# A change to a kernel

A Trainium2 kernel in raw Bass for eight cores. Each change is traced through the code before it is run; then its result is given, and at the end why.

## The inputs

From the reference program:

~~~python
D_MODEL = 1024
BATCH = 16
SEQ = 2048
DEPTH = 1
RW_HEADS = 8
RW_HEAD_DIM = 64
RW_DIM = RW_HEADS * RW_HEAD_DIM
W_LORA = 64
A_LORA = 64
G_LORA = 128
GN_EPS = 64e-5
MLA_HEADS = 8
QK_NOPE = 64
QK_ROPE = 32
V_HEAD = 64
Q_LORA = 384
KV_LORA = 256
ROPE_THETA = 10000.0
Q_BLOCK = 128
N_GROUPS = 4
EXPERTS_PER_GROUP = 8
N_EXPERTS = N_GROUPS * EXPERTS_PER_GROUP
TOP_K = 2
D_EXPERT = 256
EXPERT_BLOCK = 256
NORM_EPS = 1e-6
RW_COLS = 3 * RW_DIM + W_LORA + A_LORA + G_LORA
MLA_COLS = Q_LORA + KV_LORA + QK_ROPE
GATE_COLS = 2 * D_MODEL
IN_COLS = RW_COLS + MLA_COLS + GATE_COLS
def setup_inputs(seed: int = 0) -> dict:
    key = jax.random.key(seed)
    ks = jax.random.split(key, 32)
    f32 = jnp.float32
    def nrm(k, shape, scale):
        return jax.random.normal(k, shape, f32) * scale
    L, D = DEPTH, D_MODEL
    x = jax.random.normal(ks[0], (BATCH, SEQ, D), f32)
    offsets = jax.random.randint(ks[1], (BATCH, 1), 0, 1024, dtype=jnp.int32)
    positions = offsets + jnp.arange(SEQ, dtype=jnp.int32)[None, :]
    return {
        "x": x,
        "positions": positions,
        "mix_norm_g": 1.0 + nrm(ks[2], (L, D), 0.02),
        "w_in": nrm(ks[3], (L, D, IN_COLS), D ** -0.5),
        "rw_mu": jax.random.uniform(ks[4], (L, RW_COLS), f32),
        "rw_w0": jax.random.uniform(ks[5], (L, RW_DIM), f32, -6.0, -1.0),
        "rw_w_up": nrm(ks[6], (L, W_LORA, RW_DIM), 0.1 * W_LORA ** -0.5),
        "rw_a0": nrm(ks[7], (L, RW_DIM), 0.1),
        "rw_a_up": nrm(ks[8], (L, A_LORA, RW_DIM), 0.5 * A_LORA ** -0.5),
        "rw_g_up": nrm(ks[9], (L, G_LORA, RW_DIM), G_LORA ** -0.5),
        "rw_k_k": 0.85 + nrm(ks[10], (L, RW_DIM), 0.02),
        "rw_k_a": 1.0 + nrm(ks[11], (L, RW_DIM), 0.02),
        "rw_r_k": nrm(ks[12], (L, RW_HEADS, RW_HEAD_DIM), 0.1),
        "rw_gn_w": 1.0 + nrm(ks[13], (L, RW_DIM), 0.02),
        "rw_gn_b": nrm(ks[14], (L, RW_DIM), 0.02),
        "mla_g_qa": 1.0 + nrm(ks[15], (L, Q_LORA), 0.02),
        "mla_w_q_up": nrm(ks[16], (L, Q_LORA, MLA_HEADS * (QK_NOPE + QK_ROPE)), Q_LORA ** -0.5),
        "mla_g_kva": 1.0 + nrm(ks[17], (L, KV_LORA), 0.02),
        "mla_w_kv_up": nrm(ks[18], (L, KV_LORA, MLA_HEADS * (QK_NOPE + V_HEAD)), KV_LORA ** -0.5),
        "w_branch_rw": nrm(ks[19], (L, RW_DIM, D), RW_DIM ** -0.5),
        "w_branch_mla": nrm(ks[20], (L, MLA_HEADS * V_HEAD, D), (MLA_HEADS * V_HEAD) ** -0.5),
        "w_out": nrm(ks[21], (L, D, D), D ** -0.5),
        "ffn_norm_g": 1.0 + nrm(ks[22], (L, D), 0.02),
        "moe_w_group": nrm(ks[23], (L, D, N_GROUPS), D ** -0.5),
        "moe_b_group": nrm(ks[24], (L, N_GROUPS), 0.01),
        "moe_w_router": nrm(ks[25], (L, D, N_EXPERTS), D ** -0.5),
        "moe_b_router": nrm(ks[26], (L, N_EXPERTS), 0.01),
        "moe_w_gu": nrm(ks[27], (L, N_EXPERTS, D, 2 * D_EXPERT), D ** -0.5),
        "moe_w_down": nrm(ks[28], (L, N_EXPERTS, D_EXPERT, D), D_EXPERT ** -0.5),
        "final_norm_g": 1.0 + nrm(ks[29], (D,), 0.02),
    }
~~~

## The kernel

This version passes the check below. Parts that the changes do not touch are left out, as marked.

~~~python
import math
import numpy as np
import concourse.bass as bass
import concourse.mybir as mybir
from concourse.bass_utils import run_bass_kernel_spmd
from contextlib import ExitStack
F32 = mybir.dt.float32
BF16 = mybir.dt.bfloat16
I32 = mybir.dt.int32
ALU = mybir.AluOpType
AF = mybir.ActivationFunctionType
AX = mybir.AxisListType
NB = 2
T = 2048
D = 1024
# ... lines 16 to 24 left out
CAP = T * NB
# ... lines 26 to 28 left out
NXG = 6
ATT_SCALE = 1.0 / math.sqrt(96.0)
LOGW_C = -math.exp(-0.5)
def _consts():
# ... lines 33 to 62 left out
    c["ecap"] = np.tile((np.arange(32, dtype=np.float32) * CAP)[None, :], (128, 1))
# ... lines 64 to 147 left out
    def inc(self, name, *steps):
        return self._step(name, 1, steps)
    def dma(self, name, *steps):
        return self._step(name, 16, steps)
    def at(self, *step):
        if step in self.value:
            name, v = self.value[step]
        else:
            name, v = self.known.get(step, ("unknown", 1))
        return self._get(name), v
# ... lines 158 to 161 left out
    def take(self, key):
        self.place[key] = len(self.order)
        self.order.append(key)
        return self.bank(key)
    def bank(self, key):
        return self.banks[self.place[key] % len(self.banks)]
# ... lines 168 to 170 left out
class Mem:
    def __init__(self, nc, tag, lo, hi):
        self.nc, self.tag, self.at, self.hi = nc, tag, lo, hi
    def new(self, name, cols, dt):
        size = cols * (2 if dt == BF16 else 4)
        t = self.nc.alloc_sbuf_tensor_at(f"{self.tag}_{name}", [128, cols], dt, offset=self.at)
        self.at += (size + 31) // 32 * 32
        assert self.at <= self.hi, (self.tag, name, self.at, self.hi)
        return t
class Kernel:
    def __init__(self, known):
# ... lines 182 to 184 left out
        self.T = Ticks(nc, st, known)
# ... lines 186 to 191 left out
        self.h2s = nc.dram_tensor("h2s", [NB * T, D], BF16, kind="Internal").ap()
        self.x1s = nc.dram_tensor("x1s", [NB * T, D], F32, kind="Internal").ap()
# ... lines 194 to 196 left out
        self.bank = [st.enter_context(nc.psum_tensor(f"ps{i}", [128, 512], F32)) for i in range(8)]
        self.win = self.wd["w_in"].rearrange("(c p) n -> p c n", p=128)
        self.place()
    def place(self):
        nc = self.nc
        m = Mem(nc, "c", 16512, 49152)
        self.c = {n: m.new(n, _CONST_SHAPES[n][1], F32) for n in CONST_NAMES if n not in ("mask_ai", "mask_sl")}
        self.pv = {n: m.new(n, W_SHAPES[n][1], F32) for n in PV_NAMES}
# ... lines 205 to 210 left out
        self.tiny = m.new("tiny", 1, F32)
        self.gneps = m.new("gneps", 1, F32)
        self.omm = m.new("omm", 14, F32)
# ... lines 214 to 222 stand in the diff
        self.W12 = m.new("W12", 64, F32)
        self.TID = m.new("TID", 32, I32)
        self.ZI = m.new("ZI", 128, I32)
        self.EQ = m.new("EQ", 2048, BF16)
        self.SD = m.new("SD", 64, I32)
        self.brt = m.new("brt", 36, F32)
        self.ssq = m.new("ssq", 32, F32)
        self.rs = m.new("rs", 32, F32)
        self.eps = m.new("eps", 1, F32)
        lo, hi = m.at, 229344
        m = Mem(nc, "i", lo, hi)
        self.c.update({n: m.new(n, _CONST_SHAPES[n][1], F32) for n in ("mask_ai", "mask_sl")})
        m = Mem(nc, "p", lo, hi)
# ... lines 236 to 251 left out
        self.lw, self.L, self.E3, self.sq, self.ki, self.KK, self.aa, self.bv, self.tk, self.rk = (
            m.new(n, 512, F32) for n in ("lw", "L", "E3", "sq", "ki", "KK", "aa", "bv", "tk", "rk"))
# ... lines 254 to 279 left out
        mla0 = m.at
# ... lines 281 to 296 left out
        m = Mem(nc, "g", mla0, hi)
        self.MT = m.new("MT", 8 * T, BF16)
        self.wg = [[m.new(f"wg{k}_{i}", 1024, BF16) for i in range(2)] for k in range(2)]
        self.wbr = [m.new(f"wbr{i}", 512, BF16) for i in range(2)]
        self.wbm = [m.new(f"wbm{i}", 1024, BF16) for i in range(2)]
# ... lines 302 to 314 stand in the diff
        self.XT = [m.new(f"XT{i}", D, BF16) for i in range(4)]
        self.h = [m.new(f"h{i}", 256, BF16) for i in range(2)]
        self.HT = [m.new(f"HT{i}", 256, BF16) for i in range(2)]
        self.e_t = [m.new(f"t{i}", 256, F32) for i in range(2)]
        self.e_u = [m.new(f"u{i}", 256, F32) for i in range(2)]
        self.Y = [m.new(f"Y{i}", D, BF16) for i in range(4)]
        self.pl = m.new("pl", 1024, F32)
# ... lines 322 to 341 left out
        self.R_all = Ring("all", B)
# ... lines 343 to 390 left out
    def sp(self, e):
        self.sp_setup(e)
        for n, (b, s) in enumerate(self.STAGES):
# ... lines 394 to 396 left out
            e.drain().then_inc(*self.T.inc("end_sp", ("end", "sp", n)))
    def none(self, e, b):
        pass
    def sp_setup(self, e):
        dma = self.T.dma
        for n in CONST_NAMES:
            e.dma_start(out=self.c[n][:], in_=self.cd[n]).then_inc(*dma("consts"))
        for n in PV_NAMES:
            e.dma_start(out=self.pv[n][:], in_=self.wd[n]).then_inc(*dma("consts"))
        e.dma_start(out=self.TID[:], in_=self.tokid).then_inc(*dma("consts"))
        e.dma_start(out=self.brt[:], in_=self.wd["b_rt"].partition_broadcast(128)).then_inc(*dma("consts", ("consts",)))
# ... lines 408 to 414 left out
    def dve_setup(self, v):
        inc, at, c = self.T.inc, self.T.at, self.c
        v.memset(self.ZI[:], 0).then_inc(*inc("setup_dve", ("zi",)))
        v.memset(self.eps[:], 1e-6)
        v.memset(self.tiny[:], 1e-24)
        v.memset(self.gneps[:], 64e-5)
        v.memset(self.MS[:], 0.0)
# ... lines 422 to 427 stand in the diff
        v.tensor_copy(out=self.id2[:], in_=c["half_id"][:])
        v.tensor_scalar_add(out=self.cen[:], in0=c["half_id"][:], scalar1=-1.0 / 64.0)
        v.tensor_scalar(out=self.omm[:], in0=self.pv["pv_mu"][:], scalar1=-1.0, scalar2=1.0, op0=ALU.mult, op1=ALU.add)
        rw = self.pv["pv_rw"]
        v.tensor_scalar_mul(out=self.rwdv[:, 0:8], in0=rw[:, 0:8], scalar1=0.5)
        v.tensor_scalar_mul(out=self.rwdv[:, 8:12], in0=rw[:, 12:16], scalar1=-1.0).then_inc(*inc("setup_dve", ("setup",)))
    def sp_norm(self, e, b):
        for i in range(16):
            g = b * 16 + i
            if i >= 3:
                e.wait_ge(*self.T.at("hb", g - 3))
            e.dma_start(out=self.a_x[i % 3][:], in_=self.x[g * 128:(g + 1) * 128, :]).then_inc(*self.T.dma(f"x_in{i % 3}", ("x", g)))
    def act_norm(self, e, b):
        inc, at = self.T.inc, self.T.at
        if b == 0:
            e.wait_ge(*at("setup"))
        for i in range(16):
# ... lines 445 to 447 left out
            e.activation(out=self.a_sq[:], in_=self.a_x[i % 3][:], func=AF.Square, accum_out=self.ssq[:, i:i + 1]).then_inc(*inc("norm_act", ("ssq", g)))
            e.wait_ge(*at("ssq", g))
            e.activation(out=r, in_=self.ssq[:, i:i + 1], func=AF.Ln, scale=1.0 / D, bias=self.eps[:, 0:1]).then_inc(*inc("norm_act", ("lnx", g)))
            e.wait_ge(*at("lnx", g))
            e.activation(out=r, in_=r, func=AF.Exp, scale=-0.5).then_inc(*inc("norm_act", ("rsx", g)))
    def dve_norm(self, v, b):
        inc, at = self.T.inc, self.T.at
        hTv = self.hT[:].rearrange("p (c t) -> p c t", c=8)
        g1 = self.pv["pv_g1"]
        for i in range(17):
            if i < 16:
# ... lines 459 to 462 left out
                v.tensor_scalar_mul(out=self.a_hb[i % 2][:], in0=self.a_x[i % 3][:], scalar1=self.rs[:, i:i + 1]).then_inc(*inc("norm_dve", ("hb", g)))
            if i > 0:
# ... lines 465 to 468 left out
                v.tensor_tensor(out=hTv[:, :, j * 128:(j + 1) * 128], in0=pt, in1=g1[:].unsqueeze(2).broadcast_to([128, 8, 128]),
                                op=ALU.mult).then_inc(*inc("norm_dve", ("hT", g), ("free", "all", ("xt", g))))
    def pe_norm(self, e, b):
        inc, at = self.T.inc, self.T.at
        for i in range(16):
            g = b * 16 + i
            pt = self.take(e, self.R_all, ("xt", g))
            ptv = pt[:].bitcast(BF16).rearrange("p (c t) -> p c t", c=8)
# ... lines 477 to 480 left out
    def take(self, e, ring, key):
        pt = ring.take(key)
        old = ring.before(key)
        if old is not None:
            e.wait_ge(*self.T.at("free", ring.name, old))
        return pt
    def rounds(self):
        for G in range(-12, 24 * 9 + 8):
# ... lines 489 to 499 left out
        inc, dma, at, c = self.T.inc, self.T.dma, self.T.at, self.c
# ... lines 501 to 585 left out
    def pe_rwkv(self, e, b):
        inc, at, R, RY = self.T.inc, self.T.at, self.R_m, self.R_y
# ... lines 588 to 608 left out
        for front, level, chain, ys, post in self.rounds():
# ... lines 610 to 653 left out
            if chain is not None:
                q, c, sub = chain
# ... lines 656 to 658 left out
                if sub == 0:
# ... lines 660 to 665 left out
                    for h in range(2):
# ... lines 667 to 669 left out
                        hs = slice(h * 64, h * 64 + 64)
# ... lines 671 to 675 left out
                if sub == 1:
# ... lines 677 to 679 left out
                    for h in range(2):
                        hs = slice(h * 64, h * 64 + 64)
# ... lines 682 to 694 left out
            if front is not None:
# ... lines 696 to 699 left out
                sl = slice(tt * 512, (tt + 1) * 512)
# ... lines 701 to 706 left out
                if h == 0 and o in (-12, -11):
# ... lines 708 to 711 left out
                    for x in (o + 12,):
                        hs = slice((hp + x) * 128, (hp + x + 1) * 128)
# ... lines 714 to 789 left out
        inc, at, R, RY = self.T.inc, self.T.at, self.R_m, self.R_y
# ... lines 791 to 900 left out
        inc, at, R, RY = self.T.inc, self.T.at, self.R_m, self.R_y
# ... lines 902 to 1064 left out
        dma, at = self.T.dma, self.T.at
# ... lines 1066 to 1070 left out
    def pe_lat(self, e, b):
        inc, at, R = self.T.inc, self.T.at, self.R_all
        hTv = self.hT[:].rearrange("p (c t) -> p c t", c=8)
        ckv = self.CKVN[:].rearrange("p (k t) -> p k t", k=2)
        for which, n, w in ((0, 3, "w_cq"), (1, 2, "w_ckv")):
            e.wait_ge(*at(w, b))
            wl = self.wlat[which][:, 0:n * 1024].rearrange("p (c n) -> p c n", c=8)
            for tt in range(4):
                sl = slice(tt * 512, (tt + 1) * 512)
# ... lines 1080 to 1107 left out
        inc, at, R = self.T.inc, self.T.at, self.R_all
# ... lines 1109 to 1140 left out
    def dve_lat(self, v, b):
        inc, at, R = self.T.inc, self.T.at, self.R_all
# ... lines 1143 to 1182 left out
        for tt in range(4):
            sl = slice(tt * 512, (tt + 1) * 512)
# ... lines 1185 to 1213 left out
        dma, at = self.T.dma, self.T.at
# ... lines 1215 to 1220 left out
    def pe_attn(self, e, b):
        inc, at = self.T.inc, self.T.at
# ... lines 1223 to 1225 left out
        ones = self.c["allones"]
        for kind, h, qt, *rest in self.attn_order():
            if kind == "qk":
                tt = qt
                sl = slice(tt * 512, (tt + 1) * 512)
# ... lines 1231 to 1260 left out
        inc, at = self.T.inc, self.T.at
# ... lines 1262 to 1283 left out
    def dve_attn(self, v, b):
        inc, at = self.T.inc, self.T.at
        TAB = self.TAB[:].rearrange("p (k t) -> p k t", k=3)
        yv = self.yml[:].rearrange("p (c t) -> p c t", c=8)
        for kind, h, qt, *rest in self.attn_order():
            if kind == "qk":
                tt = qt
                sl = slice(tt * 512, (tt + 1) * 512)
# ... lines 1292 to 1312 left out
        dma, at = self.T.dma, self.T.at
# ... lines 1314 to 1323 left out
    def pe_gate(self, e, b):
        inc, at, R = self.T.inc, self.T.at, self.R_all
# ... lines 1326 to 1328 left out
        for j in range(8):
            p = j % 2
            e.wait_ge(*at("w_gate", b, j))
            for tt in range(4):
                sl = slice(tt * 512, (tt + 1) * 512)
# ... lines 1334 to 1349 left out
    def act_gate(self, e, b):
        inc, at, R = self.T.inc, self.T.at, self.R_all
        MTv = self.MT[:].rearrange("p (c t) -> p c t", c=8)
        def half(n):
            j, tt = n // 4, n % 4
            e.wait_ge(*at("gs", b, n))
            e.activation(out=MTv[:, j, tt * 512:(tt + 1) * 512], in_=self.g_t[0][n % 2][:], func=AF.Copy, scale=0.5).then_inc(*inc("gate_act", ("MT", b, n)))
        for n in range(32):
            j, tt = n // 4, n % 4
            for k in range(2):
# ... lines 1360 to 1362 left out
                e.activation(out=self.g_t[k][n % 2][:], in_=R.bank(("g", k, b, j, tt))[:, :], func=AF.Tanh, scale=0.5).then_inc(*inc("gate_act", ("th", k, b, n), ("free", "all", ("g", k, b, j, tt))))
# ... lines 1364 to 1366 left out
    def dve_gate(self, v, b):
        inc, at, R = self.T.inc, self.T.at, self.R_all
        for n in range(32):
            j, tt = n // 4, n % 4
            for k in range(2):
# ... lines 1372 to 1374 left out
                v.scalar_tensor_tensor(out=t[:], in0=t[:], scalar=1.0, in1=R.bank((("b1", "b2")[k], b, j, tt))[:, :], op0=ALU.add, op1=ALU.mult).then_inc(
                    *inc("gate_dve", ("gmix", k, b, n), ("free", "all", (("b1", "b2")[k], b, j, tt))))
            v.wait_ge(*at("gmix", 1, b, n))
            v.tensor_tensor(out=self.g_t[0][n % 2][:], in0=self.g_t[0][n % 2][:], in1=self.g_t[1][n % 2][:], op=ALU.add).then_inc(*inc("gate_dve", ("gs", b, n)))
    def sp_out(self, e, b):
# ... lines 1380 to 1409 stand in the diff
                    pt = self.take(e, R, ("wo", g, half))
# ... lines 1411 to 1548 stand in the diff
        dma, at = self.T.dma, self.T.at
        for g in range(6):
            e.dma_start(out=self.XA[g][:], in_=self.x1s[g * 128:(g + 1) * 128, :]).then_inc(*dma(f"xa_in{g}", ("xa", g)))
        for s in range(NSLOT):
            i = self.slot(s)
# ... lines 1554 to 1558 left out
    def pool_experts(self, e, b):
        dma, at = self.T.dma, self.T.at
        last_w = e.to_reg(4095)
        e.wait_ge(*at("tok", 63))
        e.wait_ge(*at("TR"))
        e.indirect_dma_start(out=self.TB[:], out_offset=None, in_=self.tokd.rearrange("(r t) o -> r (t o)", t=128),
                             in_offset=bass.IndirectOffsetOnAxis(ap=self.TR[:, 0:1], axis=0)).then_inc(*dma("tok_rows", ("TB",)))
# ... lines 1566 to 1568 left out
        for s in range(NSLOT):
            i = self.slot(s)
            if s >= NXG:
                e.wait_ge(*at("xgt", s - NXG))
            e.indirect_dma_start(out=self.XG[s % NXG][:], out_offset=None, in_=self.h2s[:, :],
                                 in_offset=bass.IndirectOffsetOnAxis(ap=self.XI[:, i:i + 1], axis=0)).then_inc(*dma(f"x_gather{s % NXG}", ("XG", s)))
            if s >= LANES:
                e.wait_ge(*at("py", s - LANES, 1))
            e.indirect_dma_start(out=self.W[s % LANES][:], out_offset=None, in_=self.wbf[:, :], in_offset=bass.IndirectOffsetOnAxis(ap=self.WI[:, i:i + 1], axis=0),
                                 bounds_check=last_w, oob_is_err=False).then_inc(*dma(f"w_gather{s % LANES}", ("W", s)))
    def pe_experts(self, e, b):
# ... lines 1580 to 1587 stand in the diff
        pt = self.take(e, self.R_xt, ("TBt",))
        e.wait_ge(*at("TBf"))
        e.transpose(out=pt[:, 0:128], in_=self.TBf[:], identity=self.c["ident"][:]).then_inc(*inc("exp_pe", ("TBt",)))
        def tokens(s):
            pt = self.take(e, self.R_xt, ("xgt", s))[:].bitcast(BF16).rearrange("p (c t) -> p c t", c=8)
            e.wait_ge(*at("XG", s))
            for c in range(8):
                ins = e.transpose(out=pt[:, c, :], in_=self.XG[s % NXG][:, c * 128:(c + 1) * 128], identity=self.idb[:])
            ins.then_inc(*inc("exp_pe", ("xgt", s)))
        def up(s):
# ... lines 1598 to 1604 left out
            ins.then_inc(*inc("exp_pe", ("gu", s)))
# ... lines 1606 to 1610 left out
        for s in range(NSLOT):
# ... lines 1612 to 1617 left out
            ins.then_inc(*inc("exp_pe", ("hTs", s)))
# ... lines 1619 to 1622 left out
            for half in range(2):
# ... lines 1624 to 1626 left out
                ins.then_inc(*inc("exp_pe", ("py", s, half)))
    def act_experts(self, e, b):
        inc, at = self.T.inc, self.T.at
# ... lines 1630 to 1653 left out
    def dve_plan(self, v):
        inc, at, c = self.T.inc, self.T.at, self.c
        own, nb, en, ct, po, pc = c["own"], self.nb, self.en, self.ct, self.po, self.pc
        v.wait_ge(*at("cnt"))
        v.tensor_copy(out=ct[:], in_=self.R_ht.bank(("cnt",))[:, 0:32]).then_inc(*inc("plan_dve", ("ct",), ("free", "ht", ("cnt",))))
# ... lines 1659 to 1662 left out
        v.reduce_sum(out=nb[:], in_=self.pl[:].rearrange("p (x j) -> p x j", x=32), axis=AX.X).then_inc(*inc("plan_dve", ("nb",)))
        v.wait_ge(*at("nb"))
        v.tensor_tensor_scan(out=en[:], data0=c["allones"][:, 0:32], data1=nb[:], initial=0.0, op0=ALU.mult, op1=ALU.add).then_inc(*inc("plan_dve", ("en",)))
# ... lines 1666 to 1671 left out
        v.reduce_sum(out=pc[:, 0:3], in_=po[:, 0:96].rearrange("p (k x) -> p k x", k=3), axis=AX.X).then_inc(*inc("plan_dve", ("red",)))
# ... lines 1673 to 1685 left out
        v.tensor_scalar(out=self.dg[:], in0=c["ident"][:, 0:96], scalar1=pc[:, 9:10], scalar2=None, op0=ALU.mult).then_inc(*inc("plan_dve", ("dg",)))
# ... lines 1687 to 1694 left out
        v.scalar_tensor_tensor(out=po[:, 192:224], in0=po[:, 160:192], scalar=128.0, in1=c["ecap"][:], op0=ALU.mult, op1=ALU.subtract).then_inc(*inc("plan_dve", ("bs",)))
        v.wait_ge(*at("bs"))
        spv = self.sp_[:].rearrange("p (n x) -> p n x", n=64)
        v.tensor_tensor(out=spv, in0=self.EQ[:].rearrange("p (n x) -> p n x", n=64), in1=po[:, 192:224].unsqueeze(1).broadcast_to([128, 64, 32]), op=ALU.mult).then_inc(*inc("plan_dve", ("spd",)))
        v.wait_ge(*at("spd"))
        v.reduce_sum(out=self.sb[:], in_=spv, axis=AX.X).then_inc(*inc("plan_dve", ("sbd",)))
# ... lines 1701 to 1703 left out
        inc, at = self.T.inc, self.T.at
# ... lines 1705 to 1725 left out
            v.tensor_copy(out=self.Y[s % 4][:, 512:1024], in_=self.R_py.bank(("py", s, 1))[:, :]).then_inc(*inc("exp_dve", ("Y1", s), ("free", "py", ("py", s, 1))))
    def sp_final(self, e, b):
        dma, at = self.T.dma, self.T.at
# ... lines 1729 to 1736 left out
    def pool_final(self, e, b):
        for n in range(64):
            if n >= 8:
                e.wait_ge(*self.T.at("add", n - 8))
            e.indirect_dma_start(out=self.YK[n % 8][:], out_offset=None, in_=self.ysd[:, :],
                                 in_offset=bass.IndirectOffsetOnAxis(ap=self.SD[:, n:n + 1], axis=0)).then_inc(*self.T.dma(f"y_gather{n % 8}", ("yk", n)))
    def act_final(self, e, b):
        inc, at = self.T.inc, self.T.at
# ... lines 1745 to 1753 left out
        inc, at = self.T.inc, self.T.at
# ... lines 1755 to 1799 left out
~~~

## The check

Each version is built for the chip and then run in the instruction-level simulator with its race detector on. The run must end, and the outputs must be finite and agree with the reference within bounds. A version can fail by a data race, a semaphore race, a deadlock, NaN or inf, wrong values, a read of memory that it has not written, or a refusal by the build. The simulator fills memory that was never written with NaN and refuses most reads of bytes that still belong to an earlier tile.

## Change 1, to the kernel above

~~~diff
--- before.py
+++ after.py
@@ -214,9 +214,8 @@
         self.rwdv = m.new("rwdv", 12, F32)
         self.waup = m.new("waup", 512, BF16)
         self.gup = m.new("gup", 512, BF16)
-        self.LG = m.new("LG", 36, F32)
-        self.R8 = m.new("R8", 192, F32)
-        self.MM = m.new("MM", 32, F32)
+        self.sub = m.new("sub", 128, BF16)
+        self.onb = m.new("onb", 128, BF16)
         self.MS = m.new("MS", 32, F32)
         self.SRf = m.new("SRf", 64, F32)
         self.SR = m.new("SR", 64, I32)
@@ -302,13 +301,22 @@
         self.g_t = [[m.new(f"t{k}_{i}", 512, F32) for i in range(2)] for k in range(2)]
         self.wo = m.new("wo", 8 * D, BF16)
         self.wrt = m.new("wrt", 288, F32)
-        self.g_x = [m.new(f"x{i}", D, F32) for i in range(2)]
-        self.g_acc = [m.new(f"acc{i}", D, F32) for i in range(2)]
-        self.g_h2 = m.new("h2", D, F32)
-        self.g_h2T = m.new("h2T", D, F32)
+        self.g_sq = m.new("sq", D, BF16)
+        m = Mem(nc, "o", lo, mla0)
+        self.g_x = [m.new(f"x{i}", D, F32) for i in range(3)]
+        self.g_acc = [m.new(f"acc{i}", D, F32) for i in range(4)]
+        self.g_xT = [m.new(f"xT{i}", 4096, F32) for i in range(2)]
         self.g_gf = m.new("gff", D, F32)
-        self.g_hb = [m.new(f"hb{i}", D, BF16) for i in range(2)]
-        self.g_sq = m.new("sq", D, BF16)
+        self.g_hb = [m.new(f"hb{i}", D, BF16) for i in range(3)]
+        self.g_lT = m.new("lT", 512, F32)
+        self.g_LG = m.new("LG", 144, F32)
+        self.g_r = m.new("r", 104, F32)
+        self.g_m4 = m.new("m4", 16, F32)
+        self.g_m32 = m.new("m32", 128, F32)
+        self.g_mt = m.new("mt", 128, F32)
+        self.g_f, self.g_eq, self.g_sc, self.g_cs, self.g_sl = (m.new(n, 128, F32) for n in ("f", "eq", "sc", "cs", "sl"))
+        self.g_MM, self.g_ex = (m.new(n, 128, BF16) for n in ("MM", "ex"))
+        self.g_sp = m.new("sp", 256, F32)
         m = Mem(nc, "e", lo, hi)
         self.W = [m.new(f"W{i}", 6144, BF16) for i in range(LANES)]
         self.XG = [m.new(f"XG{i}", D, BF16) for i in range(NXG)]
@@ -422,6 +430,8 @@
         v.wait_ge(*at("consts"))
         v.tensor_copy(out=self.idb[:], in_=c["ident"][:])
         v.tensor_copy(out=self.mask2[:, 0:128], in_=c["mask_su"][:])
+        v.tensor_copy(out=self.sub[:], in_=c["mask_su"][:])
+        v.tensor_copy(out=self.onb[:], in_=c["allones"][:])
         v.tensor_copy(out=self.mask2[:, 128:256], in_=c["mask_iu"][:])
         v.tensor_copy(out=self.mask_ai[:], in_=c["mask_ai"][:])
         v.tensor_copy(out=self.mask_sl[:], in_=c["mask_sl"][:])
@@ -1380,30 +1390,32 @@
         dma, at = self.T.dma, self.T.at
         e.dma_start(out=self.wrt[:].rearrange("p (c n) -> p c n", c=8), in_=self.wd["w_rt"].rearrange("(c p) n -> p c n", p=128)).then_inc(*dma("w_rt", ("w_rt", b)))
         e.dma_start(out=self.g_gf[:], in_=self.wd["g_ffn"].partition_broadcast(128)).then_inc(*dma("g_ffn", ("g_ffn", b)))
-        for i in range(18):
+        for i in range(19):
             if i < 16:
                 g = b * 16 + i
-                if i >= 2:
-                    e.wait_ge(*at("acc", g - 2))
-                e.dma_start(out=self.g_x[i % 2][:], in_=self.x[g * 128:(g + 1) * 128, :]).then_inc(*dma(f"x_again{i % 2}", ("xx", g)))
-            if 1 <= i < 17:
-                g = b * 16 + i - 1
+                if i >= 3:
+                    e.wait_ge(*at("acc", g - 3))
+                e.dma_start(out=self.g_x[i % 3][:], in_=self.x[g * 128:(g + 1) * 128, :]).then_inc(*dma(f"x_again{i % 3}", ("xx", g)))
+            if 2 <= i < 18:
+                g = b * 16 + i - 2
                 e.wait_ge(*at("acc", g))
-                e.dma_start(out=self.x1s[g * 128:(g + 1) * 128, :], in_=self.g_acc[(i - 1) % 2][:]).then_inc(*dma(f"x1_out{(i - 1) % 2}", ("x1", g)))
+                e.dma_start(out=self.x1s[g * 128:(g + 1) * 128, :], in_=self.g_acc[(i - 2) % 4][:]).then_inc(*dma(f"x1_out{(i - 2) % 4}", ("x1", g)))
+            if i >= 3:
+                g = b * 16 + i - 3
                 e.wait_ge(*at("h2b", g))
-                e.dma_start(out=self.h2s[g * 128:(g + 1) * 128, :], in_=self.g_hb[(i - 1) % 2][:]).then_inc(*dma(f"h2_out{(i - 1) % 2}", ("h2s", g)))
-        for i in (14, 15):
-            g = b * 16 + i
-            e.wait_ge(*at("x1", g))
-            e.wait_ge(*at("h2s", g))
+                e.dma_start(out=self.h2s[g * 128:(g + 1) * 128, :], in_=self.g_hb[(i - 3) % 3][:]).then_inc(*dma(f"h2_out{(i - 3) % 3}", ("h2s", g)))
+        for i in range(12, 16):
+            e.wait_ge(*at("x1", b * 16 + i))
+        for i in range(13, 16):
+            e.wait_ge(*at("h2s", b * 16 + i))
     def pe_out(self, e, b):
         inc, at, R = self.T.inc, self.T.at, self.R_all
         MTv = self.MT[:].rearrange("p (c t) -> p c t", c=8)
         wov = self.wo[:].rearrange("p (c n) -> p c n", c=8)
-        h2T = self.g_h2T[:].rearrange("p (c t) -> p c t", c=8)
         wrt = self.wrt[:].rearrange("p (c n) -> p c n", c=8)
+        ident = self.c["ident"]
         e.wait_ge(*at("w_out", b))
-        for i in range(17):
+        for i in range(21):
             if i < 16:
                 g = b * 16 + i
                 for half in range(2):
@@ -1411,138 +1423,217 @@
                     for c in range(8):
                         ins = e.matmul(out=pt[:, :], lhsT=MTv[:, c, i * 128:(i + 1) * 128], rhs=wov[:, c, half * 512:(half + 1) * 512], start=c == 0, stop=c == 7)
                     ins.then_inc(*inc("out_pe", ("wo", g, half)))
-            if i > 0:
+            if 1 <= i < 17:
                 g = b * 16 + i - 1
-                e.wait_ge(*at("h2", g))
+                e.wait_ge(*at("acc", g))
                 for k in range(2):
-                    pt = self.take(e, R, ("h2T", g, k))
+                    pt = self.take(e, R, ("x1T", g, k))
                     for q in range(4):
                         c = k * 4 + q
-                        ins = e.transpose(out=pt[:, q * 128:(q + 1) * 128], in_=self.g_h2[:, c * 128:(c + 1) * 128], identity=self.c["ident"][:])
-                    ins.then_inc(*inc("out_pe", ("h2T", g, k)))
-                if i == 1:
-                    e.wait_ge(*at("w_rt", b))
-                e.wait_ge(*at("h2Ts", g))
-                pl = self.take(e, R, ("lg", g))
-                for c in range(8):
-                    ins = e.matmul(out=pl[:, 0:36], lhsT=h2T[:, c, :], rhs=wrt[:, c, :], start=c == 0, stop=c == 7)
-                ins.then_inc(*inc("out_pe", ("lg", g)))
-                pR = self.take(e, R, ("rank", g))
-                e.wait_ge(*at("MM", g))
-                e.matmul(out=pR[:, 0:32], lhsT=self.c["allones"][:], rhs=self.MS[:], start=True, stop=False)
-                e.matmul(out=pR[:, 0:32], lhsT=self.c["mask_su"][:], rhs=self.MM[:], start=False, stop=True).then_inc(*inc("out_pe", ("rank", g)))
+                        ins = e.transpose(out=pt[:, q * 128:(q + 1) * 128], in_=self.g_acc[(i - 1) % 4][:, c * 128:(c + 1) * 128], identity=ident[:])
+                    ins.then_inc(*inc("out_pe", ("x1T", g, k)))
+            if i >= 5 and (i - 5) % 4 == 0 and i < 21:
+                q = (i - 5) // 4
+                if q < 4:
+                    G = b * 4 + q
+                    xT = self.g_xT[q % 2][:].rearrange("p (c t) -> p c t", c=8)
+                    pt = self.take(e, R, ("lgT", G))
+                    if q == 0:
+                        e.wait_ge(*at("wrtg", b))
+                    e.wait_ge(*at("x1Tc", b * 16 + 4 * q + 3, 1))
+                    for c in range(8):
+                        ins = e.matmul(out=pt[0:36, :], lhsT=wrt[:, c, :], rhs=xT[:, c, :], start=c == 0, stop=c == 7)
+                    ins.then_inc(*inc("out_pe", ("lgT", G)))
+            if i >= 6 and (i - 6) % 4 == 0:
+                G = b * 4 + (i - 6) // 4
+                pt = self.take(e, R, ("lg", G))
+                e.wait_ge(*at("lgTc", G))
+                for t in range(4):
+                    ins = e.transpose(out=pt[:, t * 36:(t + 1) * 36], in_=self.g_lT[0:36, t * 128:(t + 1) * 128], identity=ident[0:36, 0:36])
+                ins.then_inc(*inc("out_pe", ("lg", G)))
+            if i >= 8 and (i - 8) % 4 == 0:
+                G = b * 4 + (i - 8) // 4
+                pt = self.take(e, R, ("rank", G))
+                e.wait_ge(*at("ex", G))
+                ptv = pt[:, 0:128].rearrange("p (t x) -> p t x", t=4)
+                e.matmul(out=ptv, lhsT=self.onb[:], rhs=self.g_ex[:].rearrange("p (x t) -> p t x", t=4), start=True, stop=False)
+                e.matmul(out=ptv, lhsT=self.sub[:], rhs=self.g_MM[:].rearrange("p (x t) -> p t x", t=4), start=False, stop=True).then_inc(*inc("out_pe", ("rank", G)))
     def act_out(self, e, b):
-        inc, at = self.T.inc, self.T.at
-        r8 = self.R8
-        for i in range(17):
+        inc, at, R = self.T.inc, self.T.at, self.R_all
+        for i in range(20):
             if i < 16:
                 g = b * 16 + i
                 r = self.rs[:, i:i + 1]
                 e.wait_ge(*at("acc", g))
-                e.activation(out=self.g_sq[:], in_=self.g_acc[i % 2][:], func=AF.Square, accum_out=self.ssq[:, i:i + 1]).then_inc(*inc("out_act", ("ss2", g)))
+                e.activation(out=self.g_sq[:], in_=self.g_acc[i % 4][:], func=AF.Square, accum_out=self.ssq[:, i:i + 1]).then_inc(*inc("out_act", ("ss2", g)))
                 e.wait_ge(*at("ss2", g))
                 e.activation(out=r, in_=self.ssq[:, i:i + 1], func=AF.Ln, scale=1.0 / D, bias=self.eps[:, 0:1]).then_inc(*inc("out_act", ("ln2", g)))
                 e.wait_ge(*at("ln2", g))
                 e.activation(out=r, in_=r, func=AF.Exp, scale=-0.5).then_inc(*inc("out_act", ("rs2", g)))
-            if i > 0:
+            if i >= 8 and (i - 8) % 4 == 0:
+                G = b * 4 + (i - 8) // 4
+                e.wait_ge(*at("gsh", G))
+                e.activation(out=self.g_r[:, 48:64], in_=self.g_r[:, 32:48], func=AF.Exp).then_inc(*inc("out_act", ("gex", G)))
+                e.wait_ge(*at("dif", G))
+                e.activation(out=self.g_r[:, 76:80], in_=self.g_r[:, 72:76], func=AF.Exp).then_inc(*inc("out_act", ("dex", G)))
+            if 1 <= i < 17:
                 g = b * 16 + i - 1
-                e.wait_ge(*at("ngm", g))
-                e.activation(out=r8[:, 12:16], in_=self.LG[:, 0:4], func=AF.Exp, bias=r8[:, 1:2], accum_out=r8[:, 2:3]).then_inc(*inc("out_act", ("gsum", g)))
-                e.wait_ge(*at("dif", g))
-                e.activation(out=r8[:, 4:5], in_=r8[:, 4:5], func=AF.Exp).then_inc(*inc("out_act", ("dex", g)))
+                q, t = (i - 1) // 4, (i - 1) % 4
+                xT = self.g_xT[q % 2][:].rearrange("p (c t) -> p c t", c=8)
+                for k in range(2):
+                    e.wait_ge(*at("x1T", g, k))
+                    if q >= 2 and t == 0 and k == 0:
+                        e.wait_ge(*at("lgT", b * 4 + q - 2))
+                    e.activation(out=xT[:, k * 4:(k + 1) * 4, t * 128:(t + 1) * 128], in_=R.bank(("x1T", g, k))[:, :].rearrange("p (c t) -> p c t", c=4), func=AF.Copy).then_inc(
+                        *inc("out_act", ("x1Tc", g, k), ("free", "all", ("x1T", g, k))))
+            if i >= 5 and (i - 5) % 4 == 0:
+                G = b * 4 + (i - 5) // 4
+                e.wait_ge(*at("lgT", G))
+                if i > 5:
+                    e.wait_ge(*at("lg", G - 1))
+                e.activation(out=self.g_lT[0:36, :], in_=R.bank(("lgT", G))[0:36, :], func=AF.Copy).then_inc(*inc("out_act", ("lgTc", G), ("free", "all", ("lgT", G))))
+    def dve_group(self, v, G):
+        inc, at, R = self.T.inc, self.T.at, self.R_all
+        r = self.g_r
+        LG = self.g_LG[:].rearrange("p (t n) -> p t n", t=4)
+        q = G % 4
+        if q:
+            v.wait_ge(*at("gex", G - 1))
+        v.wait_ge(*at("lg", G))
+        v.wait_ge(*at("rs2", (G // 4) * 16 + 4 * q + 3))
+        v.tensor_tensor(out=LG, in0=R.bank(("lg", G))[:, 0:144].rearrange("p (t n) -> p t n", t=4), in1=self.rs[:, 4 * q:4 * q + 4].unsqueeze(2).broadcast_to([128, 4, 36]), op=ALU.mult).then_inc(
+            *inc("out_dve", ("lg0", G), ("free", "all", ("lg", G))))
+        v.wait_ge(*at("lg0", G))
+        v.tensor_tensor(out=LG, in0=LG, in1=self.brt[:].unsqueeze(1).broadcast_to([128, 4, 36]), op=ALU.add).then_inc(*inc("out_dve", ("LG", G)))
+        v.wait_ge(*at("LG", G))
+        v.reduce_max(out=r[:, 0:4], in_=LG[:, :, 0:4], axis=AX.X).then_inc(*inc("out_dve", ("gmx", G)))
+        v.wait_ge(*at("gmx", G))
+        gmx = r[:, 0:4].unsqueeze(2).broadcast_to([128, 4, 4])
+        v.tensor_tensor(out=r[:, 16:32].rearrange("p (t k) -> p t k", t=4), in0=LG[:, :, 0:4], in1=gmx, op=ALU.is_equal).then_inc(*inc("out_dve", ("geq", G)))
+        v.tensor_tensor(out=r[:, 32:48].rearrange("p (t k) -> p t k", t=4), in0=LG[:, :, 0:4], in1=gmx, op=ALU.subtract).then_inc(*inc("out_dve", ("gsh", G)))
+        v.wait_ge(*at("geq", G))
+        v.tensor_tensor_scan(out=r[:, 80:96], data0=self.g_m4[:], data1=r[:, 16:32], initial=0.0, op0=ALU.mult, op1=ALU.add).then_inc(*inc("out_dve", ("gsc", G)))
+        v.wait_ge(*at("gsc", G))
+        v.scalar_tensor_tensor(out=r[:, 16:32], in0=r[:, 80:96], scalar=1.0, in1=r[:, 16:32], op0=ALU.is_equal, op1=ALU.mult).then_inc(*inc("out_dve", ("g1", G)))
+        v.wait_ge(*at("g1", G))
+        v.tensor_scalar(out=self.g_f[:].rearrange("p (g k) -> p g k", k=8), in0=r[:, 16:32].unsqueeze(2).broadcast_to([128, 16, 8]),
+                        scalar1=-1.0, scalar2=1e30, op0=ALU.add, op1=ALU.mult).then_inc(*inc("out_dve", ("pen", G)))
+        v.wait_ge(*at("pen", G))
+        fin = self.g_f[:].rearrange("p (t x) -> p t x", t=4)
+        v.tensor_tensor(out=fin, in0=fin, in1=LG[:, :, 4:36], op=ALU.add).then_inc(*inc("out_dve", ("fin", G)))
+    def dve_choice(self, v, G):
+        inc, at = self.T.inc, self.T.at
+        r = self.g_r
+        fin = self.g_f[:].rearrange("p (t x) -> p t x", t=4)
+        EQ = self.EQ[:].rearrange("p (g k x) -> p g k x", g=32, k=2)[:, 4 * G:4 * G + 4]
+        eq, sc = self.g_eq, self.g_sc
+        eqv, scv = eq[:].rearrange("p (t x) -> p t x", t=4), sc[:].rearrange("p (t x) -> p t x", t=4)
+        for k in range(2):
+            v.wait_ge(*(at("fin2", G) if k else at("fin", G)))
+            v.reduce_max(out=r[:, 64 + 4 * k:68 + 4 * k], in_=fin, axis=AX.X).then_inc(*inc("out_dve", ("top", G, k)))
+            v.wait_ge(*at("top", G, k))
+            v.tensor_tensor(out=eqv, in0=fin, in1=r[:, 64 + 4 * k:68 + 4 * k].unsqueeze(2).broadcast_to([128, 4, 32]), op=ALU.is_equal).then_inc(*inc("out_dve", ("eq", G, k)))
+            v.wait_ge(*at("eq", G, k))
+            v.tensor_tensor_scan(out=sc[:], data0=self.g_m32[:], data1=eq[:], initial=0.0, op0=ALU.mult, op1=ALU.add).then_inc(*inc("out_dve", ("sc", G, k)))
+            v.wait_ge(*at("sc", G, k))
+            v.scalar_tensor_tensor(out=EQ[:, :, k, :], in0=scv, scalar=1.0, in1=eqv, op0=ALU.is_equal, op1=ALU.mult).then_inc(*inc("out_dve", ("first", G, k)))
+            v.wait_ge(*at("first", G, k))
+            if k == 0:
+                v.scalar_tensor_tensor(out=fin, in0=EQ[:, :, 0, :], scalar=-2e30, in1=fin, op0=ALU.mult, op1=ALU.add).then_inc(*inc("out_dve", ("fin2", G)))
+        if G % 4:
+            v.wait_ge(*at("dex", G - 1))
+        v.tensor_tensor(out=r[:, 72:76], in0=r[:, 68:72], in1=r[:, 64:68], op=ALU.subtract).then_inc(*inc("out_dve", ("dif", G)))
+        MM = self.g_MM[:].rearrange("p (x t) -> p t x", t=4)
+        if G:
+            v.wait_ge(*at("rank", G - 1))
+        v.tensor_tensor(out=MM, in0=EQ[:, :, 0, :], in1=EQ[:, :, 1, :], op=ALU.add).then_inc(*inc("out_dve", ("MM", G)))
+        v.wait_ge(*at("MM", G))
+        MMx = self.g_MM[:].rearrange("p (x t) -> p x t", t=4)
+        csx = self.g_cs[:].rearrange("p (x t) -> p x t", t=4)
+        v.tensor_tensor_scan(out=self.g_cs[:], data0=self.g_mt[:], data1=self.g_MM[:], initial=0.0, op0=ALU.mult, op1=ALU.add).then_inc(*inc("out_dve", ("cs", G)))
+        v.wait_ge(*at("cs", G))
+        if G:
+            v.wait_ge(*at("MS", G - 1))
+        v.tensor_tensor(out=csx, in0=csx, in1=self.MS[:].unsqueeze(2).broadcast_to([128, 32, 4]), op=ALU.add).then_inc(*inc("out_dve", ("cm", G)))
+        v.wait_ge(*at("cm", G))
+        v.tensor_tensor(out=self.g_ex[:].rearrange("p (x t) -> p x t", t=4), in0=csx, in1=MMx, op=ALU.subtract).then_inc(*inc("out_dve", ("ex", G)))
+        v.tensor_copy(out=self.MS[:], in_=csx[:, :, 3]).then_inc(*inc("out_dve", ("MS", G)))
+    def dve_place(self, v, G):
+        inc, at, R = self.T.inc, self.T.at, self.R_all
+        r = self.g_r
+        EQ = self.EQ[:].rearrange("p (g k x) -> p g k x", g=32, k=2)[:, 4 * G:4 * G + 4]
+        W12 = self.W12[:, 8 * G:8 * G + 8].rearrange("p (t k) -> p t k", k=2)
+        v.wait_ge(*at("rank", G))
+        v.tensor_tensor(out=self.g_sl[:].rearrange("p (t x) -> p t x", t=4), in0=R.bank(("rank", G))[:, 0:128].rearrange("p (t x) -> p t x", t=4),
+                        in1=self.c["ecap"][:].unsqueeze(1).broadcast_to([128, 4, 32]), op=ALU.add).then_inc(*inc("out_dve", ("slot", G), ("free", "all", ("rank", G))))
+        v.wait_ge(*at("slot", G))
+        spv = self.g_sp[:].rearrange("p (k t x) -> p k t x", k=2, t=4)
+        for k in range(2):
+            v.tensor_tensor(out=spv[:, k], in0=EQ[:, :, k, :], in1=self.g_sl[:].rearrange("p (t x) -> p t x", t=4), op=ALU.mult).then_inc(*inc("out_dve", ("sp", G, k)))
+        v.wait_ge(*at("sp", G, 1))
+        v.reduce_sum(out=r[:, 96:104], in_=self.g_sp[:].rearrange("p (n x) -> p n x", x=32), axis=AX.X).then_inc(*inc("out_dve", ("sr", G)))
+        v.wait_ge(*at("sr", G))
+        srt = r[:, 96:104].rearrange("p (k t) -> p t k", k=2)
+        v.tensor_copy(out=self.SRf[:, 8 * G:8 * G + 8].rearrange("p (t k) -> p t k", k=2), in_=srt)
+        v.tensor_copy(out=self.SR[:, 8 * G:8 * G + 8].rearrange("p (t k) -> p t k", k=2), in_=srt).then_inc(*inc("out_dve", ("SR", G)))
+        v.wait_ge(*at("gex", G))
+        v.reduce_sum(out=r[:, 4:8], in_=r[:, 48:64].rearrange("p (t k) -> p t k", t=4), axis=AX.X).then_inc(*inc("out_dve", ("gs", G)))
+        v.wait_ge(*at("dex", G))
+        v.tensor_scalar_add(out=r[:, 8:12], in0=r[:, 76:80], scalar1=1.0).then_inc(*inc("out_dve", ("de1", G)))
+        v.wait_ge(*at("de1", G))
+        v.reciprocal(out=r[:, 4:12], in_=r[:, 4:12]).then_inc(*inc("out_dve", ("rec", G)))
+        v.wait_ge(*at("rec", G))
+        v.tensor_tensor(out=W12[:, :, 0], in0=r[:, 8:12], in1=r[:, 4:8], op=ALU.mult).then_inc(*inc("out_dve", ("w1", G)))
+        v.wait_ge(*at("w1", G))
+        v.tensor_tensor(out=W12[:, :, 1], in0=r[:, 4:8], in1=W12[:, :, 0], op=ALU.subtract).then_inc(*inc("out_dve", ("w2", G)))
     def dve_out(self, v, b):
         inc, at, R = self.T.inc, self.T.at, self.R_all
-        r8, LG = self.R8, self.LG
-        EQ = self.EQ[:].rearrange("p (n x) -> p n x", n=64)
-        g2 = self.pv["pv_g2"]
-        h2T = self.g_h2T[:].rearrange("p (c t) -> p c t", c=8)
         if b == 0:
             v.wait_ge(*at("setup"))
-        for i in range(17):
+        for m, n in ((self.g_m4, 4), (self.g_m32, 32), (self.g_mt, 4)):
+            v.memset(m[:], 1.0).then_inc(*inc("out_dve", ("ones", b, m.name)))
+            v.wait_ge(*at("ones", b, m.name))
+            v.memset(m[:].rearrange("p (a n) -> p a n", n=n)[:, :, 0:1], 0.0).then_inc(*inc("out_dve", ("gmask", b, m.name)))
+        v.wait_ge(*at("gmask", b, self.g_mt.name))
+        v.wait_ge(*at("w_rt", b))
+        wrt = self.wrt[:].rearrange("p (c n) -> p c n", c=8)
+        v.tensor_tensor(out=wrt, in0=wrt, in1=self.pv["pv_g2"][:].unsqueeze(2).broadcast_to([128, 8, 36]), op=ALU.mult).then_inc(*inc("out_dve", ("wrtg", b)))
+        for i in range(22):
             if i < 16:
                 g = b * 16 + i
-                acc = self.g_acc[i % 2]
+                acc = self.g_acc[i % 4]
                 v.wait_ge(*at("xx", g))
-                if i >= 2:
-                    v.wait_ge(*at("x1", g - 2))
+                if i >= 4:
+                    v.wait_ge(*at("x1", g - 4))
+                    v.wait_ge(*at("x1T", g - 4, 1))
                 for half in range(2):
                     hs = slice(half * 512, (half + 1) * 512)
                     v.wait_ge(*at("wo", g, half))
                     steps = [("acc", g)] if half else []
-                    v.tensor_tensor(out=acc[:, hs], in0=R.bank(("wo", g, half))[:, :], in1=self.g_x[i % 2][:, hs], op=ALU.add).then_inc(*inc("out_dve", ("free", "all", ("wo", g, half)), *steps))
+                    v.tensor_tensor(out=acc[:, hs], in0=R.bank(("wo", g, half))[:, :], in1=self.g_x[i % 3][:, hs], op=ALU.add).then_inc(*inc("out_dve", ("free", "all", ("wo", g, half)), *steps))
+            if 1 <= i < 17:
+                g = b * 16 + i - 1
                 v.wait_ge(*at("rs2", g))
-                if i > 0:
-                    v.wait_ge(*at("h2T", g - 1, 1))
-                v.tensor_scalar_mul(out=self.g_h2[:], in0=acc[:], scalar1=self.rs[:, i:i + 1]).then_inc(*inc("out_dve", ("h2", g)))
-                v.wait_ge(*at("h2", g))
-                if i == 0:
+                if i == 1:
                     v.wait_ge(*at("g_ffn", b))
-                if i >= 2:
-                    v.wait_ge(*at("h2s", g - 2))
-                v.tensor_tensor(out=self.g_hb[i % 2][:], in0=self.g_h2[:], in1=self.g_gf[:], op=ALU.mult).then_inc(*inc("out_dve", ("h2b", g)))
-            if i > 0:
-                g = b * 16 + i - 1
-                for k in range(2):
-                    v.wait_ge(*at("h2T", g, k))
-                    steps = [("h2Ts", g)] if k else []
-                    v.tensor_tensor(out=h2T[:, k * 4:(k + 1) * 4, :], in0=R.bank(("h2T", g, k))[:, :].rearrange("p (c t) -> p c t", c=4),
-                                    in1=g2[:, k * 4:(k + 1) * 4].unsqueeze(2).broadcast_to([128, 4, 128]), op=ALU.mult).then_inc(*inc("out_dve", ("free", "all", ("h2T", g, k)), *steps))
-                v.wait_ge(*at("lg", g))
-                v.tensor_tensor(out=LG[:], in0=R.bank(("lg", g))[:, 0:36], in1=self.brt[:], op=ALU.add).then_inc(*inc("out_dve", ("LG", g), ("free", "all", ("lg", g))))
-                v.wait_ge(*at("LG", g))
-                v.reduce_max(out=r8[:, 0:1], in_=LG[:, 0:4], axis=AX.X).then_inc(*inc("out_dve", ("gmx", g)))
-                v.wait_ge(*at("gmx", g))
-                v.tensor_scalar(out=r8[:, 8:12], in0=LG[:, 0:4], scalar1=r8[:, 0:1], scalar2=None, op0=ALU.is_equal).then_inc(*inc("out_dve", ("geq", g)))
-                v.tensor_scalar_mul(out=r8[:, 1:2], in0=r8[:, 0:1], scalar1=-1.0).then_inc(*inc("out_dve", ("ngm", g)))
-                v.wait_ge(*at("geq", g))
-                v.tensor_scalar(out=r8[:, 16:48].rearrange("p (g k) -> p g k", g=4), in0=r8[:, 8:12].unsqueeze(2).broadcast_to([128, 4, 8]),
-                                scalar1=-1.0, scalar2=1e30, op0=ALU.add, op1=ALU.mult).then_inc(*inc("out_dve", ("pen", g)))
-                v.wait_ge(*at("pen", g))
-                v.tensor_tensor(out=r8[:, 16:48], in0=r8[:, 16:48], in1=LG[:, 4:36], op=ALU.add).then_inc(*inc("out_dve", ("fin", g)))
-                v.wait_ge(*at("fin", g))
-                v.max(out=r8[:, 48:56], in_=r8[:, 16:48]).then_inc(*inc("out_dve", ("top", g)))
-                v.wait_ge(*at("top", g))
-                v.tensor_tensor(out=r8[:, 4:5], in0=r8[:, 49:50], in1=r8[:, 48:49], op=ALU.subtract).then_inc(*inc("out_dve", ("dif", g)))
-                for k in range(2):
-                    v.tensor_scalar(out=EQ[:, 2 * g + k, :], in0=r8[:, 16:48], scalar1=r8[:, 48 + k:49 + k], scalar2=None, op0=ALU.is_equal).then_inc(*inc("out_dve", ("eq", g, k)))
-                v.wait_ge(*at("eq", g, 1))
-                if i > 1:
-                    v.wait_ge(*at("rank", g - 1))
-                    v.tensor_tensor(out=self.MS[:], in0=self.MS[:], in1=self.MM[:], op=ALU.add).then_inc(*inc("out_dve", ("MS", g)))
-                elif b:
-                    v.tensor_tensor(out=self.MS[:], in0=self.MS[:], in1=self.MM[:], op=ALU.add).then_inc(*inc("out_dve", ("MS", g)))
-                if g:
-                    v.wait_ge(*at("MS", g))
-                v.tensor_tensor(out=self.MM[:], in0=EQ[:, 2 * g, :], in1=EQ[:, 2 * g + 1, :], op=ALU.add).then_inc(*inc("out_dve", ("MM", g)))
-                v.wait_ge(*at("gsum", g))
-                v.reciprocal(out=r8[:, 3:4], in_=r8[:, 2:3]).then_inc(*inc("out_dve", ("gr2", g)))
-                v.wait_ge(*at("dex", g))
-                v.tensor_scalar_add(out=r8[:, 4:5], in0=r8[:, 4:5], scalar1=1.0).then_inc(*inc("out_dve", ("de1", g)))
-                v.wait_ge(*at("de1", g))
-                v.reciprocal(out=r8[:, 4:5], in_=r8[:, 4:5]).then_inc(*inc("out_dve", ("de2", g)))
-                v.wait_ge(*at("de2", g))
-                v.tensor_tensor(out=self.W12[:, 2 * g:2 * g + 1], in0=r8[:, 4:5], in1=r8[:, 3:4], op=ALU.mult).then_inc(*inc("out_dve", ("w1", g)))
-                v.wait_ge(*at("w1", g))
-                v.tensor_tensor(out=self.W12[:, 2 * g + 1:2 * g + 2], in0=r8[:, 3:4], in1=self.W12[:, 2 * g:2 * g + 1], op=ALU.subtract).then_inc(*inc("out_dve", ("w2", g)))
-                v.wait_ge(*at("rank", g))
-                v.tensor_tensor(out=r8[:, 120:152], in0=R.bank(("rank", g))[:, 0:32], in1=self.c["ecap"][:], op=ALU.add).then_inc(*inc("out_dve", ("slot", g), ("free", "all", ("rank", g))))
-                v.wait_ge(*at("slot", g))
-                for k in range(2):
-                    v.tensor_tensor(out=r8[:, 152:184], in0=EQ[:, 2 * g + k, :], in1=r8[:, 120:152], op=ALU.mult).then_inc(*inc("out_dve", ("sp", g, k)))
-                    v.wait_ge(*at("sp", g, k))
-                    v.reduce_sum(out=self.SRf[:, 2 * g + k:2 * g + k + 1], in_=r8[:, 152:184], axis=AX.X).then_inc(*inc("out_dve", ("sr", g, k)))
-                    v.wait_ge(*at("sr", g, k))
-                v.tensor_copy(out=self.SR[:, 2 * g:2 * g + 2], in_=self.SRf[:, 2 * g:2 * g + 2]).then_inc(*inc("out_dve", ("SR", g)))
+                if i >= 4:
+                    v.wait_ge(*at("h2s", g - 3))
+                v.scalar_tensor_tensor(out=self.g_hb[(i - 1) % 3][:], in0=self.g_acc[(i - 1) % 4][:], scalar=self.rs[:, i - 1:i], in1=self.g_gf[:], op0=ALU.mult, op1=ALU.mult).then_inc(*inc("out_dve", ("h2b", g)))
+            if i >= 6 and (i - 6) % 4 == 0:
+                self.dve_group(v, b * 4 + (i - 6) // 4)
+            if i >= 7 and (i - 7) % 4 == 0:
+                self.dve_choice(v, b * 4 + (i - 7) // 4)
+            if i >= 8 and (i - 8) % 4 == 0:
+                self.dve_place(v, b * 4 + (i - 8) // 4)
     def pool_out(self, e, b):
         if b == 0:
             e.wait_ge(*self.T.at("tok0"))
-        for i in range(16):
-            g = b * 16 + i
-            e.wait_ge(*self.T.at("SR", g))
-            for k in range(2):
-                n = 2 * g + k
+        for q in range(4):
+            G = b * 4 + q
+            e.wait_ge(*self.T.at("SR", G))
+            for n in range(8 * G, 8 * G + 8):
                 e.indirect_dma_start(out=self.tokd[:, :], out_offset=bass.IndirectOffsetOnAxis(ap=self.SR[:, n:n + 1], axis=0),
-                                     in_=self.TID[:, g:g + 1], in_offset=None).then_inc(*self.T.dma("tok_scatter", ("tok", n)))
+                                     in_=self.TID[:, n // 2:n // 2 + 1], in_offset=None).then_inc(*self.T.dma("tok_scatter", ("tok", n)))
     def slot(self, s):
         return (s % LANES) * RUN + s // LANES
     def sp_experts(self, e, b):
@@ -1580,8 +1671,7 @@
         inc, at = self.T.inc, self.T.at
         ones = self.c["allones"]
         pt = self.take(e, self.R_ht, ("cnt",))
-        e.matmul(out=pt[:, 0:32], lhsT=ones[:], rhs=self.MS[:], start=True, stop=False)
-        e.matmul(out=pt[:, 0:32], lhsT=ones[:], rhs=self.MM[:], start=False, stop=True).then_inc(*inc("exp_pe", ("cnt",)))
+        e.matmul(out=pt[:, 0:32], lhsT=ones[:], rhs=self.MS[:], start=True, stop=True).then_inc(*inc("exp_pe", ("cnt",)))
         pt = self.take(e, self.R_py, ("bc",))
         e.wait_ge(*at("dg"))
         e.matmul(out=pt[:, 0:96], lhsT=ones[:], rhs=self.dg[:], start=True, stop=True).then_inc(*inc("exp_pe", ("bc",)))
~~~

### Trace

1. The diff, hunk by hunk.
 - `place`, constants: `LG`, `R8`, `MM` go; bf16 `sub` and `onb` come.
 - `place`, stage buffers: out-stage tiles move to `Mem(nc, "o", lo, mla0)`, with `g_x` 3 deep, `g_acc` 4, `g_xT` 2, `g_hb` 3, plus one set of group tiles.
 - `dve_setup`: two copies fill `sub` and `onb`.
 - `sp_out`: 19 trips, depths 3, 4, 3, and a new tail of waits.
 - `pe_out`: 21 trips; keys `x1T`, `lgT`, `lg`, `rank`, the last three per group G of four token blocks.
 - `act_out`: 20 trips; Square/Ln/Exp, the group exps, `x1Tc` and `lgTc` copies.
 - `dve_group`, `dve_choice`, `dve_place`, and `dve_out` with 22 trips.
 - `pool_out`: scatters per group.
 - `pe_experts`: `cnt` from `MS` alone.

2. Constants. `sub` and `onb` take 256 bytes each; the removed tiles took 160 + 768 + 128, so `lo` falls. The copies stand after `v.wait_ge(*at("consts"))` and before the DVE increment `("setup",)`. Their PE reader comes after `ex`, which DVE issues after `v.wait_ge(*at("setup"))`. Both are written before use.

3. Space of region "o". `g_x` 12288, `g_acc` 16384, `g_xT` 32768, `gff` 4096, `hb` 6144, `lT` 2048, `LG` 576, `r` 416, `m4` 64, `m32` 512, `mt` 512, five tiles 2560, `MM` and `ex` 512, `sp` 1024: 79904 bytes. `mla0` comes from left-out lines, so the limit cannot be formed. Region "g" only shrinks, so `MT` and `wo` still fit.

4. SP depths. Trip i=3 waits `acc(0)` and loads into `g_x[0]`; the same trip stores `g_acc[1]` for block 1, and `g_hb[0]` for block 0 after `h2b(0)`. DVE at i=4 waits `x1(0)` and `x1T(0,1)` before rewriting `g_acc[0]`. Is the Square read of `g_acc[0]` also over? DVE trip 1 waited `rs2(0)`, which follows `ss2(0)` on ACT. For `g_hb`, DVE i=4 writes block 3 into `g_hb[0]` after `h2s(0)`. The last trips: i=17 stores x1 block 15, i=18 stores h2 block 15, and the tail waits the last four and last three. This closes.

5. PE schedule. `lgT` at i=5, 9, 13, 17 (q=0..3), waiting `x1Tc(4q+3, 1)`; `lg` at 6, 10, 14, 18; `rank` at 8, 12, 16, 20. `range(21)` reaches 20, so all four ranks are issued. The transposes read `g_lT[0:36, ...]` with `ident[0:36, 0:36]`, 36 partitions on both. Is the wide output of `rank`, `ptv`, inside a bank? 128 fp32 columns, yes.

6. DVE schedule. `dve_group` at 6, 10, 14, 18; `dve_choice` at 7, 11, 15, 19; `dve_place` at 8, 12, 16, 20. `range(22)` reaches 20, so G = 4b+3 is placed.

7. First trips for cycles. DVE i=6 waits `lg(0)`. PE gives it at i=6 after `lgTc(0)`; ACT gives that at its i=5 after `lgT(0)`; PE gave that at i=5 after `x1Tc(3,1)`, which ACT gives at its i=4 from `x1T(3,1)` of PE i=4. No step needs a later DVE trip. PE i=8 waits `ex(0)` from DVE i=7. ACT i=8 waits `acc(8)` of DVE i=8, then `gsh(0)` and `dif(0)` of DVE i=6 and 7, all issued before `dve_place(0)` at DVE i=8. That group runs through.

8. ACT schedule, the group exps. `if i >= 8 and (i - 8) % 4 == 0:` in `for i in range(20):`. The hits are i=8 (G=0), i=12 (G=1), i=16 (G=2). The next hit is i=20, which `range(20)` does not reach; its last trip is 19. The `lgTc` copies hit 5, 9, 13, 17, so those are complete for four groups. Is there any other place that gives `gex` or `dex` for the fourth group? Those keys occur in ACT only in this block. For b=0, `("gex", 3)` and `("dex", 3)` are never produced; for b=1 neither are those of G=7.

9. Who waits on them. `dve_place` has, unconditionally, `v.wait_ge(*at("gex", G))` and later `v.wait_ge(*at("dex", G))`. At DVE i=20 with b=0 this is G=3. `at` looks in `self.value`, which no `inc` of that key has filled, and falls to `self.known.get(step, ("unknown", 1))`. Unless `known` holds it, which no increment could have put there, the wait is for semaphore "unknown" to reach 1, and no printed step increments that name. DVE stays at that wait. It lies after the `SR` increment, so POOL's scatters of G=3 still go out, and SP, PE and ACT finish their trips; the wait stops only DVE.

10. Does anything let DVE go on? The semaphore name is not one of the counters `out_act` or the like, so an ACT increment from another step does not meet it. Lines 64 to 147, in which `_get` probably sits, are left out; whether they refuse an unknown step cannot be seen. On the printed lines DVE never increments `gs`, `rec` or `w2` of G=3, nor ends its stage.

11. The remaining places. `g_ex` in bf16: each partition has at most 32 blocks with one or two picks, so counts stay at 64 or below and are exact in 8 bits; the matmul sums in fp32. `MM` of G is rewritten only after `rank(G-1)`, and that wait covers `g_ex` too, since both matmuls of the group come before the increment. The `MS` copy reads `csx` after `cm`; the later add waits `MS(G-1)`. `cnt` from `MS` alone fits, since `MS` now includes every group through 7.

12. Other operand checks. `g_f` with penalty: `(eq - 1) * 1e30`, finite, and the first pass subtracts 2e30, finite. The `reduce_max` and scans run on VectorE from SBUF, and each PSUM-reading `tensor_tensor` has one PSUM input. The Trainium skill's PSUM page allows one tensor input from PSUM, so these stand. `g_r[:, 48:64]` is rewritten only by ACT behind `gsh(G)`, and DVE's `gsh(G)` follows the wait for `gex(G-1)`; the read of `48:64` in `dve_place(G-1)` is an earlier DVE trip.

13. Weighing. The riskiest other matter is the unseen size up to `mla0`, only possible. The fault of steps 8 and 9 is met on every schedule, in the first batch: ACT ends one trip short of the fourth group's exps, and DVE waits for them unconditionally. Earlier trips run through without a printed fault. The forecast is a run that stops in the out stage of b=0 with DVE waiting for ever.

Verdict before the run: it deadlocks (chance of passing: 4 in 100).

### Result

The version deadlocked.

~~~text
DeadlockException: Deadlock detected!
simulate(): machine quiescent with 5 timeline(s) still parked — deadlock:
  Core 0: DVE is stuck at I-40047 (EventSemaphore, just before kernel.py:1580): unknown (Sem177) is 0 and must be >= 1. Nothing found on this core adds to it.
  Core 0: PL is stuck at I-45840 (EventSemaphore): end_dve (Sem104) is 5 and must be >= 6. DVE I-40057 (Drain, just after kernel.py:1588) would add 1, but comes 10 instructions after I-40047, where DVE is stuck; 8 more instructions would add to it.
  Core 0: SP is stuck at I-47684 (EventSemaphore, just before kernel.py:449): end_dve (Sem104) is 5 and must be >= 6. DVE I-40057 (Drain, just after kernel.py:1588) would add 1, but comes 10 instructions after I-40047, where DVE is stuck; 8 more instructions would add to it.
  Core 0: PE is stuck at I-13244 (EventSemaphore): end_dve (Sem104) is 5 and must be >= 6. DVE I-40057 (Drain, just after kernel.py:1588) would add 1, but comes 10 instructions after I-40047, where DVE is stuck; 8 more instructions would add to it.
  Core 0: ACT is stuck at I-32400 (EventSemaphore): end_dve (Sem104) is 5 and must be >= 6. DVE I-40057 (Drain, just after kernel.py:1588) would add 1, but comes 10 instructions after I-40047, where DVE is stuck; 8 more instructions would add to it.
~~~

## Trying a fix

Step 8 found this. DVE's stop at unknown (Sem177), 0 against 1, fits `v.wait_ge(*at("gex", G))` for G = 3 in `dve_place`. The other four engines are stuck on end_dve (Sem104), 5 against 6. A repair must give `gex` and `dex` of the fourth group, so `act_out` needs trip 20.

~~~diff
--- before.py
+++ after.py
@@ -1461,5 +1461,5 @@
     def act_out(self, e, b):
         inc, at, R = self.T.inc, self.T.at, self.R_all
-        for i in range(20):
+        for i in range(21):
             if i < 16:
                 g = b * 16 + i
~~~

Trip 20 meets only the block of group exps, with G = 3 and then 7. Its waits, `gsh` and `dif`, come from DVE trips 18 and 19, before `dve_place` at DVE trip 20, so no cycle arises. The new increments are the last of `out_act` in the stage. The remaining risk is what the deadlock hid: whether region "o" collides with a left-out load, the second batch, and the router's values. The printed lines show no fault there. Chance of passing: 87 in 100.

The patched version passed the check.

The patch cures the fault: the patched version passed, so the space of region "o", the second batch and the router's values, which the forecast left open, hold in the check. It was not run on a chip. It only issues the missing exponentials, adds no order beyond their own waits and gives up nothing of the change. The printed code shows no other place to mend; the change's hunks were not tested one by one.

## Why change 1 failed

The deciding rule, that a wait needs an increment that some engine issues, comes from the code and the message. Before the change both exponentials stood under `if i > 0:` in ACT's `range(17)`, and DVE's waits for them stood under the same condition and range, so the two ended together. On a chip the same wait would not end (not run); the Trainium skill's page on debugging hangs lists an unsatisfiable semaphore wait as a hang.

The trace in hindsight. The forecast was right, and by the true cause. Step 8 decided it, counting ACT's hits against `range(20)`; step 9 followed the missing key to "unknown".

Step 9 is partly false: "the wait stops only DVE". DVE is the one stopped at that key, but SP, PE, ACT and PL, their trips done, are parked too, at the stage end.

Step 10 left open whether `_get`, probably in left-out lines, refuses an unknown step; the result settles that it did not, as the program was built and ran to the wait. Step 3's unseen `mla0` is settled as well: the build accepted the space, and the patched version passed with it.

To carry over. When a change regroups per-block work into every-fourth-trip blocks on several engines, list the last trip each block needs and compare it with that engine's own `range`, above all where another engine waits for the block without condition.
